# A change to a kernel

A Trainium2 kernel in raw Bass. Each change is traced through the code before it is run; then its result is given, and at the end why.

## The inputs

From the reference program:

~~~python
D_MODEL = 1024
BATCH = 1
SEQ = 512
DEPTH = 2
DEC_BATCH = 8
DEC_SEQ = 16
PAST_LEN = 512
CHUNK = 64
Q_BLOCK = 128
MIX_DIM = D_MODEL
D_FF = 2816
FFN_RES = 0.5
EPS = 1e-6
MLA_HEADS = 8
MLA_NOPE = 64
MLA_ROPE = 32
MLA_V = 64
MLA_Q_LORA = 256
MLA_KV_LORA = 128
ROPE_THETA = 10000.0
MLA_SCALE = (MLA_NOPE + MLA_ROPE) ** -0.5
ML_HEADS = 4
ML_DK = 64
ML_DV = 64
ML_CONV = 4
HG_HEADS = 4
HG_DK = 64
HG_DV = 64
SPLIT_SIZES = (MLA_Q_LORA, MLA_KV_LORA, MLA_ROPE,
               2 * ML_HEADS * ML_DK, ML_HEADS * ML_DV, ML_HEADS * ML_DV, ML_HEADS, ML_HEADS,
               HG_HEADS * HG_DK, HG_HEADS * HG_DK, HG_HEADS * HG_DV, HG_HEADS * HG_DV)
IN_DIM = sum(SPLIT_SIZES)
kernel_name = 'hybrid_stream_mla_mlstm_hgrn2_step'
~~~

The reference program's inputs, by name, type and shape:

~~~text
x_prompt: float32 [1, 512, 1024]
x_sample: float32 [8, 16, 1024]
cache_ckv: float32 [2, 8, 512, 128]
cache_kpe: float32 [2, 8, 512, 32]
state_mlstm_c: float32 [2, 8, 4, 64, 64]
state_mlstm_n: float32 [2, 8, 4, 64]
state_mlstm_m: float32 [2, 8, 4]
state_mlstm_conv: float32 [2, 8, 3, 512]
state_hgrn: float32 [2, 8, 4, 64, 64]
ln_gains: float32 [2, 6, 1024]
w_ffn_in: float32 [2, 2, 1024, 5632]
w_ffn_out: float32 [2, 2, 2816, 1024]
w_in: float32 [2, 1024, 2472]
w_out: float32 [2, 1024, 1024]
mla_q_norm: float32 [2, 256]
mla_kv_norm: float32 [2, 128]
mla_w_uq: float32 [2, 256, 768]
mla_w_uk: float32 [2, 128, 8, 64]
mla_w_uv: float32 [2, 128, 8, 64]
ml_conv_w: float32 [2, 4, 512]
ml_conv_b: float32 [2, 512]
ml_gate_bias: float32 [2, 2, 4]
hg_lb_raw: float32 [2, 256]
hg_norm: float32 [2, 64]
~~~

## The kernel

This version passes the check below. Parts that the changes do not touch are left out, as marked.

~~~python
from contextlib import ExitStack
import numpy as np
import concourse.bass as bass
from concourse import mybir
F32 = mybir.dt.float32
F32R = mybir.dt.float32r
U8 = mybir.dt.uint8
ACT = mybir.ActivationFunctionType
ALU = mybir.AluOpType
AX_X = mybir.AxisListType.X
P = 128
LAYERS, D, DFF = 2, 1024, 2816
TP, NSEQ, TS = 512, 8, 16
T = TP + NSEQ * TS
HALF = T // 2
KD = D // P
TILES = T // P
PT_ = TP // P
# ... lines 19 to 21 left out
H, NOPE, ROPE, QL, KVL = 8, 64, 32, 256, 128
QK = NOPE + ROPE
MLA_SCALE = float(QK) ** -0.5
MH, DK = 4, 64
# ... lines 26 to 30 left out
FFN_UNITS = UP_A + DOWN + UP_B + DOWN
PROJ_UNITS, OUT_UNITS = 10, 4
FFN0 = 0
PROJ = FFN_UNITS
# ... lines 35 to 46 left out
PIECES = [(c, slice(h * (T // 2), (h + 1) * (T // 2))) for h in range(2) for c in range(HALVED)] + \
    [(c, slice(0, T)) for c in range(HALVED, KD)]
NPC = len(PIECES)
READ = KD - 2
SPLIT_PRE = {0: 0, 1: NPC, 2: 2 * NPC + KD}
SPLIT_MIX = 2 * NPC
G_LN, G_Q, G_KV, G_CW, G_CB, G_END = 0, 48, 50, 51, 67, 71
# ... lines 54 to 91 left out
    def __init__(self, sem, per_layer, credit=0):
        self.sem, self.per_layer, self.credit = sem, per_layer, credit
    def nth(self, l, k):
        return self.sem, l * self.per_layer + (k + 1 + self.credit)
class Chain:
    def __init__(self, eng, sem):
        self.eng, self.sem, self.n = eng, sem, 0
    def link(self, ins):
        self.n += 1
        ins.then_inc(self.sem, 1)
        self.eng.wait_ge(self.sem, self.n)
def encoder(nc, A, O):
# ... lines 104 to 107 left out
    def sem(name):
        return ctx.enter_context(nc.semaphore(name))
    def event(name, per_layer, credit=0):
        return Event(sem(name), per_layer, credit)
    X = tile(ctx, "x", [P, KD, T])
    Y = tile(ctx, "y", [P, KD, T])
# ... lines 114 to 122 left out
    CNT = tile(ctx, "cnt", [P, 4, NSEQ * 3])
# ... lines 124 to 144 left out
    GB = tile(ctx, "gb", [P, 2, T])
    UB = tile(ctx, "ub", [P, 2, T])
    R = tile(ctx, "r", [P, T])
    IDENT = tile(ctx, "ident", [P, P])
    ONES = tile(ctx, "ones", [P, P])
    PAR = tile(ctx, "par", [P, LAYERS * G_END + 2 * LAYERS])
    GBIAS = tile(ctx, "gbias", [36, LAYERS])
    HGN = tile(ctx, "hgn", [P, LAYERS, DK])
    HB = tile(ctx, "hb", [P, LAYERS, 6])
    COLS = tile(ctx, "cols", [P, TILES + 1])
    RT, EPSC = COLS[:, 0:TILES], COLS[:, TILES:TILES + 1]
    SPIN = tile(ctx, "spin", [P, 1], F32R)
    PS = ctx.enter_context(nc.psum_tensor("ps", [P, 8, 512], F32))
    SY, SX = UB[:, 0, :], UB[:, 1, :]
    END_X, END_Y = (0, 6, 0, 6, 0), (4, 6, 0, 4, 6)
    psf = PS[:, :, :].rearrange("p b n -> p (b n)")
# ... lines 161 to 181 left out
    HGG = tile(s_hg, "hgg", [P, TILES, MH, DK])
# ... lines 183 to 190 left out
    EXTP = tile(s_ml, "extp", [P, 4, TP + 3])
    EXTS = tile(s_ml, "exts", [P, 4, NSEQ, TS + 3])
    MISC = tile(s_ml, "misc", [P, T])
    CQ = tile(s_mla, "cq", [P, 2, T])
    CKVT = tile(s_mla, "ckvt", [P, T])
    KPER = tile(s_mla, "kper", [P, T])
    WUQ = tile(s_mla, "wuq", [P, 2, H, P])
    WUK = tile(s_mla, "wuk", [P, H, NOPE])
    WUV = tile(s_mla, "wuv", [P, H * 64])
# ... lines 200 to 222 left out
    QPE = tile(s_w, "qpe", [P, NSEQ, H, TS])
    CTOK = tile(s_w, "ctok", [P, TILES, KVL])
    s_p = ExitStack()
    WUKT = tile(s_p, "wukt", [NOPE, H, P])
    QT = tile(s_p, "qt", [P, 2, T])
    KT = tile(s_p, "kt", [P, 2, TP])
    VM = tile(s_p, "vm", [P, PT_, H * 64])
    PB = tile(s_p, "pb", [P, 2, TP])
# ... lines 231 to 241 left out
    MX = tile(s_w, "mx", [P, 4, 4])
    s_w.close()
    ROPET, SWAP, PAIR, KPT = UB[NOPE:P, 0, :], UB[0:QK, 1, 0:P], UB[NOPE:P, 1, P:P + ROPE], GB
    SC, DROP = PB[0:NSEQ * 3, 0, :], KPER[0:MH, :]
# ... lines 246 to 272 left out
    drained = sem("drained")
# ... lines 274 to 283 left out
    xl_ready = event("xl_ready", 3 * NPC + KD)
# ... lines 285 to 290 left out
    hl_ready = event("hl_ready", n_h, 2)
    mla_in = sem("mla_in")
# ... lines 293 to 299 stand in the diff
    v_ps, v_sb = event("v_ps", PT_), event("v_sb", PT_)
    qk_ps, qk_sb, q_ready = event("qk_ps", 2 * H), event("qk_sb", 2 * H), event("q_ready", 2 * H)
# ... lines 302 to 304 left out
    s_ps, nm_sb, exp_sb = event("s_ps", NT), event("nm_sb", NT), event("exp_sb", NT)
    t_ps, pt_sb = event("t_ps", NT), event("pt_sb", NT)
# ... lines 307 to 313 stand in the diff
    spv_ps, ol_sb = event("spv_ps", NSEQ), event("ol_sb", NSEQ)
    uo_ps, mla_done = event("uo_ps", 1), event("mla_done", 1)
# ... lines 316 to 318 left out
    cnt_sb = event("cnt_sb", 1)
    cs_ps, cn_ps, cn_sb = event("cs_ps", 1), event("cn_ps", 1), event("cn_sb", 1)
    ext_sb, conv_sb, csilu_sb = event("ext_sb", 1), event("conv_sb", 2), event("csilu_sb", 2)
# ... lines 322 to 327 left out
        event(n, TILES) for n in ("nb_ps", "mk_ps", "wexp_sb", "wt_sb", "kw_sb"))
# ... lines 329 to 334 left out
        event(n, 1) for n in ("za_sb", "zl_sb", "zs_sb", "zk_sb", "zd_sb", "ze_sb", "bc_sb"))
    kk_sb, hd_sb, he_sb, hq_sb = event("kk_sb", 1), event("hd_sb", 7), event("he_sb", 7), event("hq_sb", 7)
# ... lines 337 to 340 left out
        event(n, TILES) for n in ("kdt_sb", "ho_ps", "hsq_sb", "hrs_sb", "hr_sb", "oo_sb"))
# ... lines 342 to 352 left out
    def unit(l, base, i, j):
        return l * UNITS + (base + j) + 2 * i
    def turn(l, base, i, j):
        return (l * (UNITS // 2) + (base // 2 + 1) + i) * LOAD_INC
    def gain(l, g):
        at = l * G_Q + g if g < G_Q else LAYERS * G_Q + l * NB_COLS + g - G_Q
        return PAR[:, at:at + 1]
    def held(eng):
        eng.sem_inc(passed, 1)
# ... lines 362 to 498 left out
    def _(pe):
# ... lines 500 to 588 left out
        def spin(out, n):
            for _ in range(n):
                pe.matmul(out, SPIN[:, 0:1].broadcast_to([P, P]), SPIN[:, 0:1].broadcast_to([P, 512]),
                          start=True, stop=True)
# ... lines 593 to 653 left out
        def proj(l):
            first_pair(l, PROJ, 1)
            held(pe)
            with pe.Fori(1, 3) as i:
                for j in range(2):
                    wide_unit(l, unit(l, PROJ, i, j), j, None)
            for i in range(2):
                for j in range(2):
                    begin(unit(l, PROJ + 6, i, j))
                    if i == 0 and j == 0:
                        for t in range(TILES):
# ... lines 665 to 733 stand in the diff
                if n < NLEV - 1:
                    pe.wait_ge(*hq_sb.nth(l, n))
# ... lines 736 to 749 left out
        def head_queries(l, h, half):
            if h:
                pe.wait_ge(*q_ready.nth(l, 2 * (h - 1) + half))
                pe.wait_ge(*qk_sb.nth(l, 2 * (h - 1) + half))
            for c in range(2):
                mm = pe.matmul(PS[:, half, 0:HALF], WUQ[:, c, h, :], CQ[:, c, half * HALF:(half + 1) * HALF],
                               start=c == 0, stop=c == 1)
            mm.then_inc(qk_ps.sem, 1)
        def pair_keys(l, pair):
            if pair:
                pe.wait_ge(*ql_sb.nth(l, 2 * pair - 1))
            pe.matmul(PS[:, 2, :], WUK[:, 2 * pair:2 * pair + 2, :].rearrange("p h d -> p (h d)"), CKVT[:, 0:TP],
                      start=True, stop=True).then_inc(keys_ps.sem, 1)
# ... lines 763 to 843 left out
        def stream_transpose(l, b):
# ... lines 845 to 853 left out
            pe.transpose(PS[:, 3, 0:P], PNEW[:, b, :], IDENT[:, :]).then_inc(spt_ps.sem, 1)
        def stream_values(l, b):
            pe.wait_ge(*spt_sb.nth(l, min(b + 1, NSEQ - 1)))
            for k in range(5):
                keys = CC[b % CBUF][:, k, :] if k < 4 else CTOK[:, PT_, :]
                mm = pe.matmul(latent_out(), keys, SPT[:, b % 2, k * P:(k + 1) * P],
                               start=k == 0, stop=k == 4)
# ... lines 861 to 871 stand in the diff
            for n in range(NT):
                h, i = divmod(n, PT_)
                if i == 1 and h + 1 < H:
                    head_queries(l, h + 1, 1)
# ... lines 876 to 894 left out
            pe.wait_ge(*exp_sb.nth(l, NT - 1))
            held(pe)
            spin(PS[:, 4, :], 3)
            pair_output(l, H // 2 - 1)
            pe.wait_ge(*kn_sb.nth(l, 0))
            stream_scores(l, 0)
            level_step(l, 0)
            stream_keys(l, 1)
            stream_rope_keys(l, 1)
            level_step(l, 1)
# ... lines 905 to 1114 left out
    def over(ap, n):
        return ap.unsqueeze(1).broadcast_to([ap.shape[0], n, ap.shape[1]])
    def two(ap):
        if len(ap.shape) == 3:
            return ap.rearrange("p a (h t) -> p (a h) t", h=2)
        return ap.rearrange("p (h t) -> p h t", h=2)
# ... lines 1121 to 1129 left out
    def _(act):
        chain = Chain(act, act_chain)
        def run(out, in_, func, **kw):
            return nc.scalar.activation(out, in_, func, **kw)
        def logarithms():
            nc.scalar.preload_act_table_set("natural_log_exp_and_others")
# ... lines 1136 to 1247 left out
        def square_x(l, c, pre):
            if c >= 3:
                act.wait_ge(*pre_added.nth(l, ADD * pre + c - 3))
            run(GB[:, c % 2, :] if c else SX, X[:, c, :], ACT.Square).then_inc(sq_ready.sem, 1)
        def high_of_x(l, pre, residual, n):
            c, cut = PIECES[n]
            if residual is not None:
                act.wait_ge(*x_ready.nth(residual[0], NPC * residual[1] + n))
            run(XH[:, c, cut], X[:, c, cut], ACT.Copy, scale=gain(l, 16 * pre + c)).then_inc(xh_ready.sem, 1)
            if cut.stop == T:
                square_x(l, c, pre)
        def proj(l):
            for n in range(PROJ_UNITS):
# ... lines 1261 to 1280 stand in the diff
                if n == 4:
                    act.wait_ge(*zd_sb.nth(l, 0))
# ... lines 1283 to 1313 stand in the diff
                    act.wait_ge(*s_ps.nth(l, PT_ * (h - 1) - 1))
                    act.wait_ge(*ql_ps.nth(l, h - 2))
                run(QT[0:NOPE, h % 2, half * HALF:(half + 1) * HALF], PS[0:NOPE, half, 0:HALF], ACT.Copy,
                    scale=MLA_SCALE).then_inc(qk_sb.sem, 1)
            def head_keys(h):
# ... lines 1319 to 1321 left out
                run(KT[0:NOPE, h % 2, :], PS[64 * (h % 2):64 * (h % 2) + 64, 2, :], ACT.Copy).then_inc(kt_sb.sem, 1)
# ... lines 1323 to 1327 left out
            def probabilities(n):
# ... lines 1329 to 1332 left out
                run(PB[:, n % 2, 0:(i + 1) * P], PS[:, 3 + n % 2, 0:(i + 1) * P], ACT.Exp,
                    bias=MX[:, n % 4, 1:2], accum_out=MX[:, n % 4, 2:3]).then_inc(exp_sb.sem, 1)
# ... lines 1335 to 1343 left out
            def gates_in():
                act.wait_ge(stored, l * (16 * LAYER_STORES) + 16 * 4)
                run(R[0:MH, :], MISC[32:32 + MH, :], ACT.Identity, bias=GBIAS[32:36, l:l + 1])
                run(GB[0:MH, 0, :], MISC[0:MH, :], ACT.Identity, bias=GBIAS[0:4, l:l + 1]).then_inc(ga_sb.sem, 1)
            def gates_log():
                act.wait_ge(*gab_sb.nth(l, 0))
                chain.link(run(GB[0:MH, 1, :], GB[0:MH, 1, :], ACT.Exp, scale=-1.0))
                run(GB[0:MH, 1, :], GB[0:MH, 1, :], ACT.Ln, bias=ONES[0:MH, 0:1]).then_inc(gl_sb.sem, 1)
            def first_tap(c):
                if c == 0:
                    act.wait_ge(*ext_sb.nth(l, 0))
                w, b = gain(l, G_CW + c), gain(l, G_CB + c)
                run(QKC[:, c, 0:TP], EXTP[:, c, 0:TP], ACT.Identity, scale=w, bias=b)
                run(QKC[:, c, TP:T].rearrange("p (b t) -> p b t", t=TS), EXTS[:, c, :, 0:TS], ACT.Identity,
                    scale=w, bias=b).then_inc(tap_sb.sem, 1)
            def gates_exp():
# ... lines 1360 to 1365 left out
                run(UB[0:MH, 0, :], UB[0:MH, 0, :], ACT.Exp).then_inc(ge_sb.sem, 1)
            def gate_columns():
                act.wait_ge(*gt_ps.nth(l, 0))
                run(GT[:, :, :].rearrange("p t g -> p (t g)"), psf[:, 0:T], ACT.Copy)
                run(DGB[:, :, :].rearrange("p h n -> p (h n)"), PS[:, 1, 256:280], ACT.Copy).then_inc(gt_sb.sem, 1)
            for half in range(2):
# ... lines 1372 to 1377 stand in the diff
            latent_queries(0)
            transposed(0)
            for n in range(NT):
# ... lines 1381 to 1393 left out
                if i == 2:
                    if h + 2 < H:
# ... lines 1396 to 1403 stand in the diff
                    gates_log()
                if n in (2, 5, 6, 8):
                    first_tap((2, 5, 6, 8).index(n))
# ... lines 1407 to 1410 left out
            def stream_keys(b):
# ... lines 1412 to 1415 left out
                run(KPT[0:ROPE, b % 2, 0:PAST], PS[0:ROPE, 1, :], ACT.Copy).then_inc(ct_sb.sem, 1)
            def stream_exp(b):
# ... lines 1418 to 1420 left out
                run(SP[:, b % 2, :], psf[:, 4 * 512:4 * 512 + PAST + TS], ACT.Exp,
                    bias=MX[:, b % 2, 1:2], accum_out=MX[:, b % 2, 2:3]).then_inc(sexp_sb.sem, 1)
            def stream_transposed(b):
# ... lines 1424 to 1426 left out
                run(SPT[:, b % 2, :], psf[:, 1024:1024 + T], ACT.Copy).then_inc(spt_sb.sem, 1)
            act.wait_ge(stored, l * (16 * LAYER_STORES) + 16 * 6)
            stream_keys(0)
            run(KN[:, :], KPER[NOPE:QK, TP:T], ACT.Copy).then_inc(kn_sb.sem, 1)
# ... lines 1431 to 1435 left out
            for b in range(NSEQ):
# ... lines 1437 to 1444 left out
                if b == 0:
                    act.wait_ge(ml_in, (l + 1) * 64)
                    run(MASKR[:, :, :], MASK[:, :, :], ACT.Copy)
                    run(IDR[:, :], IDENT[:, :], ACT.Copy).then_inc(mr_sb.sem, 1)
                if b == 4:
                    act.wait_ge(*conv_sb.nth(l, 1))
                    run(QE[:, :, :], BC[:, :, :], ACT.Exp)
                if b == 5:
                    act.wait_ge(*kd_sb.nth(l, 0))
# ... lines 1454 to 1459 stand in the diff
            act.wait_ge(*uo_ps.nth(l, 0))
            run(Y[:, 0:4, TP:T], PS[:, 3, :].rearrange("p (c t) -> p c t", t=P), ACT.Copy).then_inc(mla_done.sem, 1)
        def decays(l, n):
            act.wait_ge(*hd_sb.nth(l, n))
            w = TP if n < 3 else T
            run(DD[n % 2][:, :, 0:w], DD[n % 2][:, :, 0:w], ACT.Exp).then_inc(he_sb.sem, 1)
        def recurrent(l):
# ... lines 1467 to 1473 left out
            def keys(t):
# ... lines 1475 to 1477 left out
                run(KDT[:, t % 2, :], PS[:, 3, 0:256], ACT.Copy).then_inc(kdt_sb.sem, 1)
            def inverse_rms(t):
                act.wait_ge(*ho_ps.nth(l, t))
                run(OSQ[:, :, :].rearrange("p h v -> p (h v)"), HOUT, ACT.Square).then_inc(hsq_sb.sem, 1)
                act.wait_ge(*hrs_sb.nth(l, t))
                chain.link(run(ORM[:, 1, :], ORM[:, 0, :], ACT.Ln, bias=EPSC[:, 0:1], scale=1.0 / DK))
                run(ORM[:, 1, :], ORM[:, 1, :], ACT.Exp, scale=-0.5).then_inc(hr_sb.sem, 1)
# ... lines 1485 to 1565 left out
    def _(dve):
        chain = Chain(dve, dve_chain)
        V = nc.vector
# ... lines 1569 to 1600 left out
        def down(l, base, add):
            def step(i, j):
# ... lines 1603 to 1605 left out
                ins = V.tensor_tensor(y, ps, y, ALU.add) if add else V.tensor_copy(y, ps)
# ... lines 1607 to 1614 left out
        def last_half(l, stage, h):
# ... lines 1616 to 1621 left out
            else:
                y = Y[:, KD - 1, h * HALF:(h + 1) * HALF]
                ins = V.tensor_tensor(y, PS[:, 4 + h, 0:HALF], y, ALU.add)
# ... lines 1625 to 1702 left out
        def hgrn_sums(l):
            dve.wait_ge(*ze_sb.nth(l, 0))
            chain.link(V.tensor_tensor(ZA, ZL, ZE, ALU.add))
            for g in range(2):
                for at in (*range(0, TP, P), *range(TP, T, TS)):
                    w = P if at < TP else TS
                    ins = V.tensor_tensor_scan(HF[:, g, at:at + w], ONES[:, 0:w], ZA[:, g, at:at + w], 0.0,
                                               ALU.mult, ALU.add)
            ins.then_inc(bc_sb.sem, 1)
        def output_gate(l):
# ... lines 1713 to 1718 stand in the diff
                j = n % 2
                b = 4 * j
                if 2 <= n < PROJ_UNITS - 1:
                    split_lo(l, PROJ + n - j, 0, j + 1)
# ... lines 1723 to 1728 stand in the diff
                    chain.link(V.tensor_copy(RT[:, :], PS[:, 3, 0:TILES]))
                four = PS[:, b:b + 4, 0:HALF].rearrange("p (c h) t -> p c h t", h=2)
                tokens = psf[:, b * 512:b * 512 + 1280].rearrange("p (t n) -> p t n", n=256)
                r_both = two(R[:, :]).unsqueeze(1).broadcast_to([P, 2, 2, HALF])
                r_token = RT[:, :].unsqueeze(2).broadcast_to([P, TILES, 256])
                if n < 3:
                    out = (HQ, HF, CQ)[n][:, :, :].rearrange("p c (h t) -> p c h t", h=2)
                    ins = V.tensor_tensor(out, four, r_both, ALU.mult)
                elif n == 3:
                    V.tensor_tensor(two(CKVT[:, :]), PS[:, b:b + 2, 0:HALF], two(R[:, :]), ALU.mult)
                    ins = V.tensor_tensor(two(MISC[:, :]), PS[:, b + 2:b + 4, 0:HALF], two(R[:, :]), ALU.mult)
                elif n in (4, 5):
                    for part in range(2):
# ... lines 1742 to 1744 left out
                        ins = V.tensor_tensor(EXTS[:, c, :, 3:3 + TS],
                                              PS[:, q + 1, TP - HALF:HALF].rearrange("p (b t) -> p b t", t=TS),
                                              R[:, TP:T].rearrange("p (b t) -> p b t", t=TS), ALU.mult)
                elif n == 6:
                    ins = V.tensor_tensor(VA[:, :, :, 0:DK],
                                          tokens.rearrange("p t (h v) -> p t h v", v=DK),
                                          RT[:, :].unsqueeze(2).unsqueeze(3).broadcast_to([P, TILES, MH, DK]), ALU.mult)
                elif n == 7:
                    ins = V.tensor_tensor(OG[:, :, :], tokens, r_token, ALU.mult)
                else:
                    out = (HI, HGG)[n - 8][:, :, :, :].rearrange("p t h v -> p t (h v)")
                    ins = V.tensor_tensor(out, tokens, r_token, ALU.mult)
                ins.then_inc(drained, 1)
# ... lines 1758 to 1789 stand in the diff
                    dve.wait_ge(*s_ps.nth(l, PT_ * (h - 1) - 1))
                    dve.wait_ge(*ql_ps.nth(l, h - 2))
                V.scalar_tensor_tensor(out=QT[NOPE:P, h % 2, half * HALF:(half + 1) * HALF],
                                       in0=PS[NOPE:P, half, 0:HALF], scalar=MLA_SCALE,
                                       in1=ROPET[:, half * HALF:(half + 1) * HALF],
                                       op0=ALU.mult, op1=ALU.mult).then_inc(q_ready.sem, 1)
# ... lines 1796 to 1803 left out
            def normalise(n):
# ... lines 1805 to 1809 left out
                V.tensor_scalar(Y[:, h // 2, at:at + 64], out, MX[:, n % 4, 3:4], None, ALU.mult).then_inc(on_sb.sem, 1)
# ... lines 1811 to 1862 left out
            def gate_exponents():
# ... lines 1864 to 1867 left out
                V.tensor_scalar(UB[0:MH, 1, :], g, -1.0, None, ALU.mult).then_inc(gd_sb.sem, 1)
            def tap_of(tap, c):
                dve.wait_ge(*tap_sb.nth(l, c))
                w = gain(l, G_CW + 4 * tap + c)
                V.scalar_tensor_tensor(out=QKC[:, c, 0:TP], in0=EXTP[:, c, tap:tap + TP], scalar=w,
                                       in1=QKC[:, c, 0:TP], op0=ALU.mult, op1=ALU.add)
                out = QKC[:, c, TP:T].rearrange("p (b t) -> p b t", t=TS)
                ins = V.scalar_tensor_tensor(out=out, in0=EXTS[:, c, :, tap:tap + TS], scalar=w, in1=out,
                                             op0=ALU.mult, op1=ALU.add)
                if tap == 3 and c >= 2:
# ... lines 1878 to 1888 stand in the diff
                    gate_forget()
                if n == 9:
# ... lines 1891 to 1910 left out
                if n == NT - 3:
                    V.memset(KPT[ROPE:64, :, 0:PAST], 0.0)
# ... lines 1913 to 1921 stand in the diff
                    .then_inc(snm_sb.sem, 1)
            def stream_output(b):
# ... lines 1924 to 1930 stand in the diff
                V.tensor_scalar(PNEW[:, b, b * TS:(b + 1) * TS], SP[:, b % 2, PAST:PAST + TS], MX[:, b % 2, 3:4],
                                None, ALU.mult)
# ... lines 1933 to 1942 left out
            for b in range(NSEQ):
# ... lines 1944 to 1955 left out
                if b == 6:
                    dve.wait_ge(*qe_sb.nth(l, 0))
# ... lines 1958 to 1963 stand in the diff
                dve.wait_ge(*kk_sb.nth(l, 0))
            if n >= 2:
                dve.wait_ge(*lv_ps.nth(l, level_end(n - 2) - 1))
            left, right = halves_of(LEVELS[n])
            q, e = QKL[n % 2], DD[n % 2]
            V.tensor_tensor(left(q), left(KK), left(e), ALU.mult)
            V.tensor_tensor(right(q), right(HQ), right(e), ALU.mult).then_inc(hq_sb.sem, 1)
        def recurrent(l):
            dve.wait_ge(*gt_sb.nth(l, 0))
            def weights(t):
# ... lines 1974 to 1977 left out
                for e in range(2):
                    ins = V.scalar_tensor_tensor(out=WT[:, t % 2, e:4:2, :],
# ... lines 1980 to 2006 left out
            def mlstm_state(t):
# ... lines 2008 to 2010 left out
                for h in range(MH):
                    rows, cols = slice(64 * (h % 2), 64 * (h % 2) + 64), slice(AUG * (h % 2), AUG * (h % 2) + AUG)
                    ins = V.scalar_tensor_tensor(out=CST[rows, h // 2, cols], in0=CST[rows, h // 2, cols],
# ... lines 2014 to 2020 left out
            def hgrn_state(t):
                for h in range(MH):
                    rows, cols = slice(64 * (h % 2), 64 * (h % 2) + 64), slice(DK * (h % 2), DK * (h % 2) + DK)
                    ins = V.scalar_tensor_tensor(out=ST[rows, h // 2, cols], in0=ST[rows, h // 2, cols],
# ... lines 2025 to 2052 left out
            for half in range(2):
                rows, cols = slice(64 * half, 64 * half + 64), slice(AUG * half, AUG * half + AUG)
                css = CSS[rows, :, :, cols].rearrange("p g (k b) a -> p (g k) b a", k=2)
                ins = V.tensor_tensor(css, css, PS[rows, 0:4, 0:4 * AUG].rearrange("p k (b a) -> p k b a", a=AUG), ALU.add)
# ... lines 2057 to 2063 left out
        def wout(l):
# ... lines 2065 to 2068 left out
            for half in range(2):
# ... lines 2070 to 2072 left out
                ins = V.tensor_tensor(ss, ss, new, ALU.add)
# ... lines 2074 to 2123 left out
        V.scalar_tensor_tensor(out=HB[:, 1, 0:4].rearrange("p (a b) -> p a b", b=2), in0=LB[:, 0:2, :], scalar=0.0,
                               in1=LB[:, 2:4, :], op0=ALU.min, op1=ALU.subtract).then_inc(dve_setup, 1)
# ... lines 2126 to 2140 left out
    def _(pool):
        chain = Chain(pool, pool_chain)
        G = nc.gpsimd
# ... lines 2144 to 2172 left out
        def mla(l):
            pool.wait_ge(unit_done, unit(l, FFN0, 0, FFN_UNITS - 1) + 3)
# ... lines 2175 to 2179 left out
            G.memset(KPER[0:NOPE, :], 0.0).then_inc(kper_zero.sem, 1)
# ... lines 2181 to 2192 left out
            pool.wait_ge(drained, unit(l, PROJ, 0, 6) + 3)
            held(pool)
            G.memset(EXTP[:, :, 0:3], 0.0)
            G.memset(VA[:, :, :, DK:AUG], 1.0).then_inc(ext_zero.sem, 1)
            pool.wait_ge(*bc_sb.nth(l, 0))
            for b in range(2):
# ... lines 2199 to 2214 stand in the diff
            G.memset(AT[:, :, :, :, :], 0.0).then_inc(ml_zero.sem, 1)
            pool.wait_ge(*cn_sb.nth(l, 0))
            held(pool)
            pool.dma_start(O["p_conv"][l, 0], Y[0:3, 2, 0:512]).then_inc(cn_stored, 16)
            pool.dma_start(O["s_conv"][l].rearrange("b r n -> (b r) n"), Y[0:24, 3, 0:512]).then_inc(cn_stored, 16)
            pool.wait_ge(*ml_zero.nth(l, 1))
            pool.wait_ge(*tok_sb.nth(l, 0))
            ktok = R[:, 0:TILES * ROPE].rearrange("p (t c) -> p t c", c=ROPE)
            store(O["p_ckv"][l, 0].rearrange("(t p) c -> p t c", p=P), CTOK[:, 0:PT_, :])
            store(O["s_ckv"][l].rearrange("b t c -> (b t) c"), CTOK[:, PT_, :])
            store(O["p_kpe"][l, 0].rearrange("(t p) c -> p t c", p=P), ktok[:, 0:PT_, :])
            store(O["s_kpe"][l].rearrange("b t c -> (b t) c"), ktok[:, PT_, :])
            for h in (2, 4):
# ... lines 2228 to 2237 stand in the diff
            for b in range(3, NSEQ):
                if b >= CBUF:
                    if b <= CBUF + 2:
                        pool.wait_ge(*hq_sb.nth(l, b - 2))
                        held(pool)
# ... lines 2243 to 2249 left out
            for cut, w in ((slice(0, TP), P), (slice(TP, T), TS)):
                b = BC[:, :, cut].rearrange("p g (n t) -> p g n t", t=w)
                ins = G.tensor_tensor(KDF[:, :, cut].rearrange("p g (n t) -> p g n t", t=w),
                                      b[..., w - 1:w].broadcast_to(list(b.shape)), b, ALU.subtract)
            ins.then_inc(kd_sb.sem, 1)
        def distances(l, n):
            h = LEVELS[n]
            if n >= 2:
                pool.wait_ge(*hq_sb.nth(l, n - 2))
            left, right = halves_of(h)
            lb, rb = left(BC), right(BC)
            ref = lb[..., h - 1:h].broadcast_to(list(lb.shape))
            G.tensor_tensor(left(DD[n % 2]), ref, lb, ALU.subtract)
            G.tensor_tensor(right(DD[n % 2]), rb, ref, ALU.subtract).then_inc(hd_sb.sem, 1)
# ... lines 2264 to 2321 left out
def kernel(**inputs):
# ... lines 2323 to 2327 left out
    arrays, ins, outs = {}, {}, {}
    for name, a in [(n, _np.ascontiguousarray(inputs[n])) for n in _INS] + list(shape_constants().items()):
        arrays[f"in_{name}_dram"] = a
        ins[name] = nc.dram_tensor(f"in_{name}_dram", a.shape, _mybir.dt.from_np(a.dtype), kind="ExternalInput").ap()
# ... lines 2332 to 2337 left out
~~~

## The check

Each version is built for the chip and then run in the instruction-level simulator with its race detector on. The run must end, and the outputs must be finite and agree with the reference within bounds. A version can fail by a data race, a semaphore race, a deadlock, NaN or inf, wrong values, a read of memory that it has not written, or a refusal by the build. The simulator fills memory that was never written with NaN and refuses most reads of bytes that still belong to an earlier tile.

## Change 1, to the kernel above

~~~diff
--- before.py
+++ after.py
@@ -293,7 +293,7 @@
     wukt_ps, wukt_sb = event("wukt_ps", 1), event("wukt_sb", 1)
     proj_sb = event("proj_sb", 2)
     rt_ps = event("rt_ps", 1)
-    mla_sq, mla_ms, mla_r = event("mla_sq", 1), event("mla_ms", 1), event("mla_r", 1)
+    mla_sq, mla_ms, mla_r = event("mla_sq", 1), event("mla_ms", 2), event("mla_r", 2)
     cq_ready, kswap_ps, kpe_ready = event("cq_ready", 1), event("kswap_ps", 1), event("kpe_ready", 1)
     kper_zero, kt_rope = event("kper_zero", 1), event("kt_rope", 1)
     tok_ps, tok_sb = event("tok_ps", 1), event("tok_sb", 1)
@@ -307,7 +307,7 @@
     pv_ps, on_sb = event("pv_ps", NT), event("on_sb", NT)
     ot_ps, o_sb = event("ot_ps", H // 2), event("o_sb", H // 2)
     cache_in = [sem(f"cache_in{c}") for c in range(CBUF)]
-    pn_zero, kn_sb = event("pn_zero", 1), event("kn_sb", 1)
+    pn_zero, kn_sb = event("pn_zero", 2), event("kn_sb", 1)
     ct_ps, ct_sb = event("ct_ps", NSEQ), event("ct_sb", NSEQ)
     ss_ps, snm_sb, sexp_sb = event("ss_ps", NSEQ), event("snm_sb", NSEQ), event("sexp_sb", NSEQ)
     sp_sb, spt_ps, spt_sb = event("sp_sb", NSEQ), event("spt_ps", NSEQ), event("spt_sb", NSEQ)
@@ -665,69 +665,84 @@
                             mm = pe.matmul(PS[:, 3, t:t + 1], R[0:1, t * P:(t + 1) * P], ONES[0:1, 0:1],
                                            start=True, stop=True)
                         mm.then_inc(rt_ps.sem, 1)
+                    if i == 1:
+                        norm_sums(l, j)
                     for t in range(TILES):
+                        if i == 0 and j == 1 and t in (0, 2):
+                            swapped_keys(l, 1 - t // 2)
                         out = PS[:, 4 * j + t // 2, (t % 2) * 256:(t % 2) * 256 + 256]
                         for k in range(KD):
                             xh, xl = XH[:, k, t * P:(t + 1) * P], XL[:, k, t * P:(t + 1) * P]
                             mm = three(out, xh, xl, WH[:, j, k * 256:(k + 1) * 256],
                                        WL[:, j, k * 256:(k + 1) * 256], k == 0, k == KD - 1)
                     mm.then_inc(unit_done, 1)
-            pe.wait_ge(drained, unit(l, PROJ, 0, 9) + 3)
+        def swapped_keys(l, h):
+            if h == 1:
+                pe.wait_ge(mla_in, (l + 1) * 96)
+            else:
+                pe.wait_ge(drained, unit(l, PROJ, 0, 6) + 3)
+            held(pe)
+            mm = pe.matmul(PS[:, 3 + 4 * h, 0:HALF], SWAP, MISC[0:QK, h * HALF:(h + 1) * HALF], start=True, stop=True)
+            if h == 0:
+                mm.then_inc(kswap_ps.sem, 1)
+        def norm_sums(l, j):
+            if j == 0:
+                pe.wait_ge(*mla_sq.nth(l, 0))
+                pe.wait_ge(*kpe_ready.nth(l, 0))
+                for h in range(2):
+                    for c in range(2):
+                        mm = pe.matmul(PS[:, 3 + 4 * h, 0:HALF], ONES[:, :], GB[:, c, h * HALF:(h + 1) * HALF],
+                                       start=c == 0, stop=c == 1)
+            else:
+                pe.wait_ge(*mla_r.nth(l, 0))
+                for h in range(2):
+                    mm = pe.matmul(PS[:, 3 + 4 * h, 0:HALF], ONES[:, :], R[:, h * HALF:(h + 1) * HALF],
+                                   start=True, stop=True)
+            mm.then_inc(mla_ms.sem, 1)
         def wout(l):
             for n in range(OUT_UNITS - 1):
                 wide_unit(l, unit(l, WOUT, n // 2, n % 2), n % 2, SPLIT_MIX if n == 0 else None)
             last_unit(l, 1, unit(l, WOUT, 1, 1), KD, 256, 2, XH, XL)
         def mla_prep(l):
-            pe.wait_ge(mla_in, (l + 1) * 96)
+            pe.wait_ge(drained, unit(l, PROJ, 0, 8) + 3)
+            pe.wait_ge(*cq_ready.nth(l, 0))
+            for half in range(2):
+                head_queries(l, 0, half)
+            pair_keys(l, 0)
+            pe.wait_ge(*kper_zero.nth(l, 0))
             held(pe)
+            for t in range(TILES):
+                pe.transpose(PS[:, 7, t * QK:(t + 1) * QK], KPER[0:QK, t * P:(t + 1) * P], IDENT[0:QK, 0:QK])
+            pe.wait_ge(drained, unit(l, PROJ, 0, 9) + 3)
             for h in range(H):
-                mm = pe.transpose(PS[0:NOPE, h // 4, (h % 4) * P:(h % 4) * P + P], WUK[:, h, :], IDENT[:, :])
+                mm = pe.transpose(PS[0:NOPE, 3 + h // 4, (h % 4) * P:(h % 4) * P + P], WUK[:, h, :], IDENT[:, :])
             mm.then_inc(wukt_ps.sem, 1)
-            pe.wait_ge(*mla_sq.nth(l, 0))
-            for h in range(2):
-                cut = slice(h * HALF, (h + 1) * HALF)
-                for c in range(2):
-                    pe.matmul(PS[:, 2 + h, 0:HALF], ONES[:, :], GB[:, c, cut], start=c == 0, stop=c == 1)
-            for h in range(2):
-                mm = pe.matmul(PS[:, 4 + h, 0:HALF], ONES[:, :], R[:, h * HALF:(h + 1) * HALF],
-                               start=True, stop=True)
-            mm.then_inc(mla_ms.sem, 1)
-            for h in range(2):
-                mm = pe.matmul(PS[:, 6 + h, 0:HALF], SWAP, MISC[0:QK, h * HALF:(h + 1) * HALF],
-                               start=True, stop=True)
-            mm.then_inc(kswap_ps.sem, 1)
-            pe.wait_ge(*mla_r.nth(l, 0))
+            for t in range(TILES):
+                mm = pe.transpose(psf[:, 5 * 512 + t * P:5 * 512 + (t + 1) * P], CKVT[:, t * P:(t + 1) * P], IDENT[:, :])
+            mm.then_inc(tok_ps.sem, 1)
+            for t in range(PT_):
+                if t == 0:
+                    pe.wait_ge(*wukt_sb.nth(l, 0))
+                if t == 2:
+                    pe.wait_ge(*tok_sb.nth(l, 0))
+                pe.matmul(PS[:, 3 + t, :], CKVT[:, t * P:(t + 1) * P], WUV[:, :], start=True, stop=True)\
+                    .then_inc(v_ps.sem, 1)
             pe.wait_ge(level_in, (l + 1) * 64)
             held(pe)
             for c in range(4):
-                mm = pe.transpose(PS[:, 4, c * 24:(c + 1) * 24], SC[:, c * P:(c + 1) * P], IDENT[0:24, 0:24])
+                mm = pe.transpose(PS[:, 7, c * 24:(c + 1) * 24], SC[:, c * P:(c + 1) * P], IDENT[0:24, 0:24])
             mm.then_inc(cs_ps.sem, 1)
-            for c in range(4):
-                pe.transpose(PS[0:3, 2, c * P:(c + 1) * P], EXTP[:, c, TP:TP + 3], IDENT[:, :])
+            for half in range(2):
+                pe.wait_ge(*q_ready.nth(l, half))
+                pe.wait_ge(*qk_sb.nth(l, half))
             pe.wait_ge(*cnt_sb.nth(l, 0))
             for c in range(4):
-                mm = pe.transpose(PS[0:24, 3, c * P:(c + 1) * P], CNT[:, c, :], IDENT[:, :])
+                pe.transpose(PS[0:3, 0, c * P:(c + 1) * P], EXTP[:, c, TP:TP + 3], IDENT[:, :])
+            for c in range(4):
+                mm = pe.transpose(PS[0:24, 1, c * P:(c + 1) * P], CNT[:, c, :], IDENT[:, :])
             mm.then_inc(cn_ps.sem, 1)
-            spin(PS[:, 5, :], 3)
-            pe.wait_ge(*cq_ready.nth(l, 0))
-            pe.wait_ge(*kpe_ready.nth(l, 0))
-            pe.wait_ge(*kper_zero.nth(l, 0))
-            for t in range(TILES):
-                pe.transpose(psf[:, 6 * 512 + t * P:6 * 512 + (t + 1) * P], CKVT[:, t * P:(t + 1) * P], IDENT[:, :])
-            for t in range(TILES):
-                mm = pe.transpose(PS[:, 5, t * QK:(t + 1) * QK], KPER[0:QK, t * P:(t + 1) * P],
-                                  IDENT[0:QK, 0:QK])
-            mm.then_inc(tok_ps.sem, 1)
-            pe.wait_ge(*wukt_sb.nth(l, 0))
-            pe.wait_ge(*cn_sb.nth(l, 0))
-            for t in range(PT_):
-                pe.matmul(PS[:, t, :], CKVT[:, t * P:(t + 1) * P], WUV[:, :], start=True, stop=True)\
-                    .then_inc(v_ps.sem, 1)
+            pe.wait_ge(*v_sb.nth(l, PT_ - 1))
             pe.wait_ge(*ext_sb.nth(l, 0))
-            held(pe)
-            spin(PS[:, 4, :], 3)
-            pe.wait_ge(*v_sb.nth(l, PT_ - 1))
-            pe.wait_ge(*tok_sb.nth(l, 0))
         def level_step(l, m):
             n, t = LEVEL_STEPS[m]
             if t == 0:
@@ -861,11 +876,9 @@
             mm.then_inc(spv_ps.sem, 1)
         def mla(l):
             mla_prep(l)
-            for half in range(2):
-                head_queries(l, 0, half)
-            pair_keys(l, 0)
             attend_scores(l, 0)
             attend_scores(l, 1)
+            pe.wait_ge(*cn_sb.nth(l, 0))
             head_queries(l, 1, 0)
             head_latents(l, 0)
             attend_transpose(l, 0)
@@ -1261,20 +1274,31 @@
                 j = n % 2
                 if 2 <= n < PROJ_UNITS - 1:
                     split_hi(l, PROJ + n - j, 0, j + 1)
-                if n in (0, 9):
-                    act.wait_ge(drained, unit(l, PROJ, 0, n) + 3)
                 if n == 0:
+                    act.wait_ge(drained, unit(l, PROJ, 0, 0) + 3)
                     run(HQ[:, :, :], HQ[:, :, :], ACT.Silu).then_inc(proj_sb.sem, 1)
-                if n == 9:
-                    run(HGG[:, :, :, :], HGG[:, :, :, :], ACT.Silu).then_inc(proj_sb.sem, 1)
                 if n == 2:
                     logarithms()
                     act.wait_ge(*za_sb.nth(l, 0))
                     chain.link(run(ZA, ZA, ACT.Exp, scale=-1.0))
                     run(ZA, ZA, ACT.Ln, bias=ONES[:, 0:1]).then_inc(zl_sb.sem, 1)
+                if n == 6:
+                    act.wait_ge(*xl_ready.nth(l, SPLIT_PRE[1] + NPC - 1))
+                    act.wait_ge(drained, unit(l, PROJ, 0, 5) + 3)
+                    act.wait_ge(*rt_ps.nth(l, 0))
+                    run(GB[:, :, :], CQ[:, :, :], ACT.Square)
+                    run(R[:, :], CKVT[:, :], ACT.Square).then_inc(mla_sq.sem, 1)
                 if n == 8:
                     act.wait_ge(drained, unit(l, PROJ, 0, 7) + 3)
                     run(OG[:, :, :], OG[:, :, :], ACT.Exp, scale=-1.0).then_inc(oexp_sb.sem, 1)
+                if n >= 8:
+                    act.wait_ge(*mla_ms.nth(l, n - 8))
+                    r = GB[:, n - 8, :]
+                    for h in range(2):
+                        ins = run(r[:, h * HALF:(h + 1) * HALF], PS[:, 3 + 4 * h, 0:HALF], ACT.Ln, bias=EPSC[:, 0:1],
+                                  scale=1.0 / (QL, KVL)[n - 8])
+                    chain.link(ins)
+                    run(r, r, ACT.Exp, scale=-0.5).then_inc(mla_r.sem, 1)
                 if n == 3:
                     act.wait_ge(*zs_sb.nth(l, 0))
                     run(KK, KK, ACT.Exp).then_inc(zk_sb.sem, 1)
@@ -1283,31 +1307,6 @@
                     chain.link(run(ZE, ZE, ACT.Exp, scale=-1.0))
                     run(ZE, ZE, ACT.Ln, bias=ONES[:, 0:1]).then_inc(ze_sb.sem, 1)
         def mla(l):
-            logarithms()
-            act.wait_ge(drained, unit(l, PROJ, 0, 9) + 3)
-            act.wait_ge(*xl_ready.nth(l, SPLIT_PRE[1] + NPC - 1))
-            run(GB[:, :, :], CQ[:, :, :], ACT.Square)
-            run(R[:, :], CKVT[:, :], ACT.Square).then_inc(mla_sq.sem, 1)
-            act.wait_ge(*wukt_ps.nth(l, 0))
-            run(WUKT[:, :, :].rearrange("n (a h) c -> n a (h c)", a=2), PS[0:NOPE, 0:2, :], ACT.Copy)\
-                .then_inc(wukt_sb.sem, 1)
-            act.wait_ge(*mla_ms.nth(l, 0))
-            run(two(GB[:, 0, :]), PS[:, 2:4, 0:HALF], ACT.Ln, bias=EPSC[:, 0:1], scale=1.0 / QL)
-            chain.link(run(two(GB[:, 1, :]), PS[:, 4:6, 0:HALF], ACT.Ln, bias=EPSC[:, 0:1], scale=1.0 / KVL))
-            run(GB[:, :, :], GB[:, :, :], ACT.Exp, scale=-0.5).then_inc(mla_r.sem, 1)
-            for n in range(2):
-                decays(l, n)
-            act.wait_ge(*cn_ps.nth(l, 0))
-            run(Y[0:3, 2, 0:512], PS[0:3, 2, :], ACT.Copy)
-            run(Y[0:24, 3, 0:512], PS[0:24, 3, :], ACT.Copy).then_inc(cn_sb.sem, 1)
-            act.wait_ge(*tok_ps.nth(l, 0))
-            run(CTOK[:, :, :].rearrange("p t c -> p (t c)"), psf[:, 6 * 512:6 * 512 + T], ACT.Copy)
-            run(R[:, 0:TILES * ROPE].rearrange("p (t c) -> p t c", c=ROPE),
-                PS[:, 5, 0:TILES * QK].rearrange("p (t c) -> p t c", c=QK)[:, :, NOPE:QK], ACT.Copy)\
-                .then_inc(tok_sb.sem, 1)
-            for t in range(PT_):
-                act.wait_ge(*v_ps.nth(l, t))
-                run(VM[:, t, :], PS[:, t, :], ACT.Copy).then_inc(v_sb.sem, 1)
             def head_queries(h, half):
                 act.wait_ge(*qk_ps.nth(l, 2 * h + half))
                 if h >= 2:
@@ -1372,6 +1371,17 @@
                 head_queries(0, half)
             for h in range(2):
                 head_keys(h)
+            act.wait_ge(*wukt_ps.nth(l, 0))
+            run(WUKT[:, :, :].rearrange("n (a h) c -> n a (h c)", a=2), PS[0:NOPE, 3:5, :], ACT.Copy)\
+                .then_inc(wukt_sb.sem, 1)
+            act.wait_ge(*tok_ps.nth(l, 0))
+            run(R[:, 0:TILES * ROPE].rearrange("p (t c) -> p t c", c=ROPE),
+                PS[:, 7, 0:TILES * QK].rearrange("p (t c) -> p t c", c=QK)[:, :, NOPE:QK], ACT.Copy)
+            run(CTOK[:, :, :].rearrange("p t c -> p (t c)"), psf[:, 5 * 512:5 * 512 + T], ACT.Copy)\
+                .then_inc(tok_sb.sem, 1)
+            act.wait_ge(*cn_ps.nth(l, 0))
+            run(Y[0:3, 2, 0:512], PS[0:3, 0, :], ACT.Copy)
+            run(Y[0:24, 3, 0:512], PS[0:24, 1, :], ACT.Copy).then_inc(cn_sb.sem, 1)
             probabilities(0)
             head_queries(1, 0)
             probabilities(1)
@@ -1396,8 +1406,8 @@
                         head_queries(h + 2, 0)
                     if h % 2 and h + 2 < H:
                         head_keys(h + 2)
-                if n in (13, 21):
-                    decays(l, 2 if n == 13 else 3)
+                if n in (0, 3, 13, 21):
+                    decays(l, (0, 3, 13, 21).index(n))
                 if n == 1:
                     gates_in()
                 if n == 4:
@@ -1454,6 +1464,8 @@
                     run(KDF[:, :, :], KDF[:, :, :], ACT.Exp)
                     run(EBL[:, :, 0:PT_], BC[:, :, ENDS_P], ACT.Exp)
                     run(EBL[:, :, PT_:12], BC[:, :, ENDS_S], ACT.Exp).then_inc(qe_sb.sem, 1)
+            act.wait_ge(drained, unit(l, PROJ, 0, 9) + 3)
+            run(HGG[:, :, :, :], HGG[:, :, :, :], ACT.Silu).then_inc(proj_sb.sem, 1)
             for k in range(2):
                 run(QKC[:, k:4:2, :], QKC[:, k:4:2, :], ACT.Silu).then_inc(csilu_sb.sem, 1)
             logarithms()
@@ -1713,6 +1725,29 @@
             dve.wait_ge(*oexp_sb.nth(l, 0))
             chain.link(V.tensor_scalar(OG[:, :, :], OG[:, :, :], 1.0, None, ALU.add))
             chain.link(V.reciprocal(OG[:, :, :], OG[:, :, :]))
+        def rotated_keys(l):
+            R_, S_ = slice(NOPE, QK), slice(QK, P)
+            dve.wait_ge(mla_in, (l + 1) * 96)
+            heads = WUQ[:, :, :, :].rearrange("p c h q -> p (c h) q")
+            V.tensor_copy(heads[:, :, QK:QK + 16], heads[:, :, NOPE + 16:QK])
+            V.tensor_copy(heads[:, :, QK + 16:P], heads[:, :, NOPE:NOPE + 16])
+            dve.wait_ge(*kswap_ps.nth(l, 0))
+            chain.link(V.tensor_tensor(KPER[R_, :], MISC[R_, :], UB[R_, 0, :], ALU.mult))
+            for h in range(2):
+                cut = slice(h * HALF, (h + 1) * HALF)
+                ins = V.tensor_tensor(MISC[R_, cut], PS[S_, 3 + 4 * h, 0:HALF], UB[S_, 0, cut], ALU.mult)
+            chain.link(ins)
+            V.tensor_tensor(KPER[S_, :], KPER[R_, :], MISC[R_, :], ALU.add)
+            chain.link(V.tensor_tensor(KPER[R_, :], KPER[R_, :], MISC[R_, :], ALU.add))
+            dve.sem_inc(kpe_ready.sem, 1)
+        def scaled_latents(l):
+            dve.wait_ge(*mla_r.nth(l, 0))
+            for c in range(2):
+                V.scalar_tensor_tensor(out=CQ[:, c, :], in0=CQ[:, c, :], scalar=gain(l, G_Q + c),
+                                       in1=GB[:, 0, :], op0=ALU.mult, op1=ALU.mult)
+            dve.wait_ge(*mla_r.nth(l, 1))
+            V.scalar_tensor_tensor(out=CKVT[:, :], in0=CKVT[:, :], scalar=gain(l, G_KV),
+                                   in1=GB[:, 1, :], op0=ALU.mult, op1=ALU.mult).then_inc(cq_ready.sem, 1)
         gate_steps = {8: output_gate, 1: hgrn_abs, 2: hgrn_log_sigmoids, 3: hgrn_difference, 5: hgrn_sums}
         def proj(l):
             for n in range(PROJ_UNITS):
@@ -1723,6 +1758,10 @@
                 if n == 0:
                     split_third_lo(l, PROJ, 1)
                     dve.wait_ge(*r_ready.nth(l, 3))
+                if n == 7:
+                    rotated_keys(l)
+                if n == 9:
+                    scaled_latents(l)
                 dve.wait_ge(unit_done, unit(l, PROJ, 0, n) + 3)
                 if n == 6:
                     dve.wait_ge(*rt_ps.nth(l, 0))
@@ -1758,32 +1797,6 @@
                 if n in gate_steps:
                     gate_steps[n](l)
         def mla(l):
-            R_, S_ = slice(NOPE, QK), slice(QK, P)
-            V.memset(QPE[ROPE:64, :, :, :], 0.0)
-            V.memset(QPE[64:P, :, :, :], 0.0)
-            V.tensor_copy(CNT[:, :, :].rearrange("p c (b r) -> p c b r", r=3), EXTS[:, :, :, TS:TS + 3])\
-                .then_inc(cnt_sb.sem, 1)
-            dve.wait_ge(mla_in, (l + 1) * 96)
-            heads = WUQ[:, :, :, :].rearrange("p c h q -> p (c h) q")
-            V.tensor_copy(heads[:, :, QK:QK + 16], heads[:, :, NOPE + 16:QK])
-            V.tensor_copy(heads[:, :, QK + 16:P], heads[:, :, NOPE:NOPE + 16])
-            dve.wait_ge(*kswap_ps.nth(l, 0))
-            chain.link(V.tensor_tensor(KPER[R_, :], MISC[R_, :], UB[R_, 0, :], ALU.mult))
-            chain.link(V.tensor_tensor(two(MISC[R_, :]), PS[S_, 6:8, 0:HALF], two(UB[S_, 0, :]), ALU.mult))
-            V.tensor_tensor(KPER[S_, :], KPER[R_, :], MISC[R_, :], ALU.add)
-            chain.link(V.tensor_tensor(KPER[R_, :], KPER[R_, :], MISC[R_, :], ALU.add))
-            dve.sem_inc(kpe_ready.sem, 1)
-            dve.wait_ge(*mla_r.nth(l, 0))
-            for c in range(2):
-                V.scalar_tensor_tensor(out=CQ[:, c, :], in0=CQ[:, c, :], scalar=gain(l, G_Q + c),
-                                       in1=GB[:, 0, :], op0=ALU.mult, op1=ALU.mult)
-            V.scalar_tensor_tensor(out=CKVT[:, :], in0=CKVT[:, :], scalar=gain(l, G_KV),
-                                   in1=GB[:, 1, :], op0=ALU.mult, op1=ALU.mult).then_inc(cq_ready.sem, 1)
-            dve.wait_ge(*cq_ready.nth(l, 0))
-            dve.wait_ge(*cs_ps.nth(l, 0))
-            held(dve)
-            V.tensor_copy(EXTS[:, :, :, 0:3],
-                          PS[:, 4, 0:96].rearrange("p (c b r) -> p c b r", c=4, r=3)).then_inc(ext_sb.sem, 1)
             def rotated(h, half):
                 dve.wait_ge(*qk_ps.nth(l, 2 * h + half))
                 if h >= 2:
@@ -1878,11 +1891,20 @@
                     ins.then_inc(conv_sb.sem, 1)
                 else:
                     chain.link(ins)
-            scaled(l, 0)
-            scaled(l, 1)
             for half in range(2):
                 rotated(0, half)
+            V.tensor_copy(CNT[:, :, :].rearrange("p c (b r) -> p c b r", r=3), EXTS[:, :, :, TS:TS + 3])\
+                .then_inc(cnt_sb.sem, 1)
+            for t in range(PT_):
+                dve.wait_ge(*v_ps.nth(l, t))
+                V.tensor_copy(VM[:, t, :], PS[:, 3 + t, :]).then_inc(v_sb.sem, 1)
+            dve.wait_ge(*cs_ps.nth(l, 0))
+            held(dve)
+            V.tensor_copy(EXTS[:, :, :, 0:3],
+                          PS[:, 7, 0:96].rearrange("p (c b r) -> p c b r", c=4, r=3)).then_inc(ext_sb.sem, 1)
             for n in range(NT):
+                if n in (4, 6):
+                    scaled(l, n // 2 - 2)
                 if n == 5:
                     gate_magnitude()
                 if n == 8:
@@ -1913,9 +1935,6 @@
                     V.memset(KPT[64:P, :, 0:PAST], 0.0)
             for n in range(NT - 3, NT):
                 normalise(n)
-            dve.wait_ge(*proj_sb.nth(l, 1))
-            gate = HGG[:, :, :, :].rearrange("p t h v -> p (t h) v")
-            V.tensor_tensor(gate, gate, over(HGN[:, l, :], TILES * MH), ALU.mult)
             def stream_maximum(b):
                 dve.wait_ge(*ss_ps.nth(l, b))
                 V.reduce_max(MX[:, b % 2, 1:2], psf[:, 4 * 512:4 * 512 + PAST + TS], AX_X, negate=True)\
@@ -1924,7 +1943,7 @@
                 dve.wait_ge(*spv_ps.nth(l, b))
                 V.tensor_copy(OLAT[:, :, b * TS:(b + 1) * TS],
                               latent_out().rearrange("p (h t) -> p h t", t=TS)).then_inc(ol_sb.sem, 1)
-            dve.wait_ge(*pn_zero.nth(l, 0))
+            dve.wait_ge(*pn_zero.nth(l, 1))
             def stream_normalise(b):
                 dve.wait_ge(*sexp_sb.nth(l, b))
                 chain.link(V.reciprocal(MX[:, b % 2, 3:4], MX[:, b % 2, 2:3]))
@@ -1958,6 +1977,9 @@
                     V.tensor_tensor(KDF[:, :, :], KDF[:, :, :], KK[:, :, :], ALU.mult).then_inc(kd_sb.sem, 1)
             dve.wait_ge(*qe_sb.nth(l, 0))
             V.tensor_tensor(QE[:, :, :], QE[:, :, :], HQ[:, :, :], ALU.mult).then_inc(qe_sb.sem, 1)
+            dve.wait_ge(*proj_sb.nth(l, 1))
+            gate = HGG[:, :, :, :].rearrange("p t h v -> p (t h) v")
+            V.tensor_tensor(gate, gate, over(HGN[:, l, :], TILES * MH), ALU.mult)
         def scaled(l, n):
             dve.wait_ge(*he_sb.nth(l, n))
             if n == 0:
@@ -2199,16 +2221,17 @@
                 cache(b)
             pool.wait_ge(unit_done, unit(l, PROJ, 0, 9) + 3)
             held(pool)
-            distances(l, 0)
-            distances(l, 1)
             pool.wait_ge(*kpe_ready.nth(l, 0))
             pool.wait_ge(*kk_sb.nth(l, 0))
             pool.wait_ge(*ext_zero.nth(l, 0))
-            pool.wait_ge(*hd_sb.nth(l, 1))
-            held(pool)
             for j in range(2):
                 ins = G.tensor_copy(KT[NOPE:P, j, :], KPER[NOPE:P, 0:TP])
             ins.then_inc(kt_rope.sem, 1)
+            pool.wait_ge(*kt_rope.nth(l, 0))
+            held(pool)
+            distances(l, 0)
+            distances(l, 1)
+            pool.wait_ge(*hd_sb.nth(l, 1))
             pool.wait_ge(*kt_rope.nth(l, 0))
             held(pool)
             G.memset(G3[:, :], 0.0).then_inc(ml_zero.sem, 1)
@@ -2228,10 +2251,15 @@
                 pool.wait_ge(*qk_sb.nth(l, 2 * h + 1))
                 held(pool)
                 distances(l, h // 2 + 1)
+            pool.wait_ge(*hd_sb.nth(l, 3))
+            held(pool)
+            G.memset(QPE[ROPE:64, :, :, :], 0.0)
+            G.memset(QPE[64:P, :, :, :], 0.0).then_inc(pn_zero.sem, 1)
             pool.wait_ge(*gd_sb.nth(l, 0))
             store(O["p_m"][l, 0].rearrange("(h a) -> h a", a=1), GB[0:MH, 0, TP - 1:TP])
             store(O["s_m"][l].rearrange("b (h a) -> h b a", a=1), GB[0:MH, 0, ENDS_S].unsqueeze(2))
             pool.wait_ge(*pv_ps.nth(l, NT - 1))
+            pool.wait_ge(*pn_zero.nth(l, 0))
             held(pool)
             G.memset(PNEW[:, :, :], 0.0).then_inc(pn_zero.sem, 1)
             cache(2)
~~~

### Trace

1. The diff, hunk by hunk.
- Events: `mla_ms`, `mla_r`, `pn_zero` go from 1 to 2 per layer.
- PE `proj`: `swapped_keys` and `norm_sums` move in, writing banks 3 and 7. The closing wait on `drained` unit 9 goes.
- PE `mla_prep`: head 0 queries and pair 0 keys come first (banks 0-2). KPER transposes go to bank 7, WUK to 3-4, CKVT to 5-6, values to 3-6, SC to 7, conv rows to 0-1.
- PE `mla`: a `cn_sb` wait before `head_queries(l, 1, 0)`.
- ACT: squares at n == 6, Ln/Exp into `GB` at n = 8, 9. The WUKT, token and conv copies follow `head_keys`. `decays` 0, 1 enter the loop, and the HGG Silu moves behind the loop over the streams.
- DVE: `rotated_keys` at n == 7, `scaled_latents` at n == 9. The VM copies come from ACT, `scaled` 0, 1 run at n = 4, 6, the gate product runs last.
- Pool: KT copy before `distances`, and the QPE memsets arrive from DVE.

2. Numbering. A wait `unit(l, PROJ, 0, n) + 3` means unit n is done or drained, as `dve.wait_ge(unit_done, unit(l, PROJ, 0, n) + 3)` precedes the drain of n. The body of `begin` is left out; by the two bank sets it guards unit n against the drain of n - 2.

3. Counts. `norm_sums` runs for j = 0, 1: two `mla_ms`. ACT n = 8, 9: two `mla_r`. Pool: two `pn_zero`. All three match the new constants.

4. Banks 3 and 7 in `proj`. Units 6-9 write banks 4j + 0..2 only.
- Bank 7 swap (unit 7, t = 0): the last reader is the drain of unit 5 (banks 4-7), guarded by `begin` of unit 7.
- Bank 3 swap (t = 2): waits `drained` unit 6. The `RT` copy of bank 3 is chain-linked before that drain.
- `norm_sums(l, 0)` waits `kpe_ready`, raised after the chain link that follows DVE's reads of both banks.
- `norm_sums(l, 1)` waits `mla_r` 0, raised by the Exp chained behind the Ln reads.
DVE drains read `psf[b*512 : b*512+1280]`, banks b..b+2, so no bank is shared with these accesses.

5. `R` and `GB`. The square into `R` waits `drained` unit 5 (last DVE read of `R`; units 6-9 use `RT`) and `rt_ps` (PE's read). ACT's Exp of n = 8 writes `GB[:, 0]` after `mla_ms` 0, which follows all matmuls on `GB`. The Trainium skill, "TensorE: Matmul & The Clock Gate", states that matmuls start and finish in program order, so one increment on the last covers the group. `GB[:, 1]` is written after `mla_ms` 1. `ZA`, `ZE`, `ZL` are defined in left-out lines, as is the load that fills `UB` with `SWAP` and `ROPET`.

6. Cycle in `proj`? PE unit 7 needs drain 6, which needs unit 6 and `rt_ps`. DVE n = 7 first runs `split_lo`, then needs `kswap_ps`, given at t = 2 of unit 7. PE unit 8 needs `mla_sq` (ACT n = 6) and `kpe_ready` (DVE n = 7). DVE n = 8 ends in `output_gate`, needing `oexp_sb`, which ACT raises before waiting `mla_ms` 0. Unit 9 needs `mla_r` 0 (ACT n = 8). DVE n = 9 needs `mla_r` 1, which follows `norm_sums(l, 1)` at the head of unit 9. The chain runs forward.

7. `mla_prep` banks.
- Banks 0-2: `drained` unit 8 precedes the writes.
- Bank 7 KPER transposes: `cq_ready` follows `mla_r` 1, which follows ACT's Ln reads. `kpe_ready` was awaited in `norm_sums`. Width 5 x 96 = 480 fits 512.
- Banks 3-6: `drained` unit 9. CKVT spans columns 2560-3199, banks 5 and 6.
- Values t = 0, 1 (banks 3, 4) wait `wukt_sb`; t = 2, 3 (banks 5, 6) wait `tok_sb`.
- SC into bank 7 follows the `tok_sb` wait. That increment sits on the CTOK copy, queued behind the bank 7 read; the Trainium skill, "PSUM — Partial Sum Buffer", calls the ScalarE queue strict FIFO, and the read has its data before the later copy completes.
- Banks 0, 1 conv rows wait `q_ready` and `qk_sb` for both halves. `head_queries(l, 1, 0)` waits `cn_sb`.
- `attend_scores` on banks 3, 4 follows `v_sb` 3.

8. `WUQ`. DVE's two copies in `rotated_keys` precede chain links and `cq_ready`, which PE awaits before `head_queries`. That closes.

9. CNT and EXTS on DVE. The new order is `V.tensor_copy(CNT..., EXTS[:, :, :, TS:TS + 3]).then_inc(cnt_sb)`, four VM copies, then `V.tensor_copy(EXTS[:, :, :, 0:3], ...)`. The read covers columns 16-18 of each row, the write columns 0-2: different bytes. The removed `dve.wait_ge(*cq_ready.nth(l, 0))` stood before `held(dve)` and ordered that write behind earlier DVE work. Does `EXTS[..., 0:3]` overlay something DVE touched? The left-out allocations decide it. PE's `cs_ps` follows `cq_ready` and `drained` 9, so all DVE work of `proj` is still ordered before the write.

10. `R` again: ACT's token copy writes `R[:, 0:160]` after `tok_ps`, later in PE order than the `norm_sums` read. `gates_in` at n == 1 overwrites `R[0:MH]` behind `stored` 16 * 4, the four token stores, which wait `tok_sb`. Closed by that wait. `gates_in` also writes `GB[0:MH, 0]`, read by `scaled_latents`, which precedes `cq_ready` and so `qk_ps`.

11. Cycle in `mla`? ACT `head_keys(0)` and `head_keys(1)` now run before the WUKT copy, while PE is inside `mla_prep`; `keys_ps` is given at its top. Their remaining waits are left out; `kt_rope` depends only on `kpe_ready`, `kk_sb`, `ext_zero` and unit 9. `decays` 0 (ACT n = 0) needs `hd_sb` 0, from Pool without further waits. `scaled` 0 at DVE n = 4, 1 at n = 6. Pool `distances(l, 2)` waits `hq_sb` 0 after `qk_sb` 5; `decays` 2 at ACT n = 13 comes later. Pool's conv stores wait `cn_sb`, now before `probabilities(0)`. `Y[:, 2]` and `Y[:, 3]` are rewritten by `normalise` only at h = 4 and on; that guard is left out.

12. QPE memsets. Pool issues them after `hd_sb` 3, i.e. after `qk_sb.nth(l, 9)`, head 4, and `hq_sb` 1. Who else writes QPE? `latent_queries(h)` on ACT runs from h = 0, its body left out. `KPT[0:ROPE]` holds the rope keys with rows 32-127 zeroed, so the queries belong in `QPE[0:ROPE]`, disjoint from rows 32-127. The reader is PE's `stream_scores(l, 0)`. The printed waits before it are `exp_sb` NT - 1 and `kn_sb` 0. DVE's `pn_zero` wait comes after its last `normalise`, and guards only later DVE work and what waits on it. `kn_sb` follows `act.wait_ge(stored, ... 16 * 6)`. Stores 5 and 6 (`p_m`, `s_m`) are issued by Pool after the memsets, but the only printed wait before them is `gd_sb`; the `pn_zero.nth(l, 0)` wait comes after them. A DMA issued behind a memset is not shown to wait for its completion. The body of `store` and the waits of `stream_scores` are left out. `ct_sb` needs cache loads; `cache(0)`, `cache(1)` are issued earlier, so they give no order either. This link stays open on the printed lines.

13. HGG. The Silu waits `drained` 9; the product waits `proj_sb` 1. Its DVE reader in `recurrent` comes many waits later.

14. Weighing. Counts agree, every moved PSUM access has a closing wait, and no cycle appears. The riskiest new access is the Pool memset of `QPE` against `stream_scores(l, 0)`; the nearest closing line is `act.wait_ge(stored, l * (16 * LAYER_STORES) + 16 * 6)` ahead of `kn_sb`, which holds if the Pool stores follow the memsets. No printed line makes a fault certain. A pass is the forecast, with a data race the likeliest alternative.

Verdict before the run: it passes the check (chance of passing: 57 in 100).

### Result

The version failed with a data race.

~~~text
RaceCondition: Single-core race (core 0)
READ(qpe) without proper synchronization with prior op WRITE(qpe) which is Pool instruction #74, but this READ is only synchronized with Pool instructions through #73.
Prior Instruction I-17837 :  PL Memset out=[dt.float32@qpe_set+32768:[[1024, 32], [1, 1024]]] mode=Const constant=0 
Current Instruction I-3919 :  PE Matmult out=[dt.float32@ps_set+2048:[[4096, 128], [1, 512]]] in=[dt.float32@gb_set:[[1280, 128], [1, 512]], dt.float32@qpe_set:[[1024, 128], [1, 128]]] start_tensor_calc=False stop_tensor_calc=True tile_size=(128, 128) tile_position=(0, 0) 
~~~

## Trying a fix

Step 12 left this link open. Pool #74 is the memset of `QPE[ROPE:64]` (offset 32768 = 32 x 1024); I-3919 is likely the bank 4 matmul of `stream_scores(l, 0)`, synchronized only through #73. PE must itself await `pn_zero` 0, which also covers rows 64-127.

~~~diff
--- before.py
+++ after.py
@@ -911,4 +911,5 @@
             pair_output(l, H // 2 - 1)
             pe.wait_ge(*kn_sb.nth(l, 0))
+            pe.wait_ge(*pn_zero.nth(l, 0))
             stream_scores(l, 0)
             level_step(l, 0)
~~~

The first `pn_zero` increment follows both `QPE` memsets, so the wait orders them before the read. The second increment comes after Pool's own wait on the first, so the count is safe. `kn_sb` already needs stores that Pool issues after the memsets, so no new cycle arises. No count or space changes. The remaining risk is another fault later in the streams that this one hid, such as one in the moved HGG work. Chance of passing: 77 in 100.

The patched version passed the check.

The run confirms that one PE wait on `pn_zero` closes the reported race and that no second fault shows; the patched version was not run on a chip. The patch cures the fault and keeps every line of the change. PE already waited there for `kn_sb`, behind stores issued after both memsets. The try says that PE must itself await `pn_zero` 0, which is too strict: moving Pool's `pn_zero.nth(l, 0)` wait ahead of the `p_m` store should also order the pair, through the stores and `kn_sb`. That was not run.

## Why change 1 failed

What orders a compute write before a reader on another engine is a chain of waits that starts from a completion increment, either of the write or of a later compute instruction of its engine, or from an explicit drain of that engine. The Trainium skill, "GPSIMD Engine Reference", agrees: completion gates whatever waits on the semaphore, not the next Pool instruction.

Before the change the memsets ran on DVE, where later chain links and `cq_ready`, awaited by PE, covered them.

Harm on a chip would need a memset still unfinished after the stores land, which no run shows.

The trace in hindsight. Step 12 found the pair and ended "This link stays open". Step 14 then forecast a pass on `act.wait_ge(stored, l * (16 * LAYER_STORES) + 16 * 6)`, "which holds if the Pool stores follow the memsets". It assumed that issue order on Pool means completion order, which step 12 had declined to grant.

The printed code showed the gap: `pool.wait_ge(*pn_zero.nth(l, 0))` stands after both stores, and the printed PE waits ahead of `stream_scores(l, 0)` do not include `pn_zero`. The bodies of `store` and `stream_scores` are left out; that they do not close the gap is known from the race report, not from the print. An unordered pair needs no unlucky schedule for the race detector to report it, so "No printed line makes a fault certain" set the wrong test. Step 3 counted the `pn_zero` increments but not who waits on each. The patched version leaves those counts as they were and adds the missing waiter.

Step 11 says `kt_rope` "depends only on" four waits; Pool also passes `drained` unit 6 and `bc_sb` first, which creates no cycle.

To carry over. When a memset moves to Pool, find a chain of waits from a completion increment, on it or on a later Pool compute instruction, or from an explicit Pool drain behind it, to the first reader on another engine; the semaphore of a DMA that Pool issues afterwards, with no wait that covers the memset and no drain in between, is not such a link. If no printed wait closes the chain, take a race as the likelier result, and name the left-out lines that could still close it.
